# A change to a kernel

A Trainium2 kernel in Tile. Each change is traced through the code before it is run; then its result is given, and at the end why.

## The inputs

From the reference program:

~~~python
D_MODEL = 1024
BATCH = 1
SEQ = 256
DEPTH = 1
N_HEADS = 16
HEAD_DIM = 64
ATTN_WIDTH = N_HEADS * HEAD_DIM
MOBA_BLOCK = 256
MOBA_TOPK = 3
MOBA_QBLOCK = 32
SSD_EXPAND = 2
SSD_INNER = SSD_EXPAND * D_MODEL
SSD_HEAD_DIM = 64
SSD_HEADS = SSD_INNER // SSD_HEAD_DIM
SSD_GROUPS = 8
SSD_STATE = 128
SSD_CONV = 4
SSD_CHUNK = 256
SSD_GN = SSD_GROUPS * SSD_STATE
SSD_CONV_CH = SSD_INNER + 2 * SSD_GN
PEER_HEADS = 8
PEER_NKEYS = 128
PEER_EXPERTS = PEER_NKEYS * PEER_NKEYS
PEER_QDIM = 256
PEER_TOPK = 16
PEER_TBLOCK = 128
N_BRANCH = 2
EPS = 1e-6
IN_COLS = 3 * ATTN_WIDTH + SSD_INNER + SSD_CONV_CH + SSD_HEADS + N_BRANCH * D_MODEL
DEPTH_2 = 2
GRID_W = 64
CTX_LEN = 256
NA_HEADS = 8
NA_HEAD_DIM = 64
NA_WIDTH = NA_HEADS * NA_HEAD_DIM
NA_KH = 8
NA_KW = 16
HG_HEADS = 4
HG_KEY_DIM = 128
HG_VAL_DIM = 128
HG_KEY = HG_HEADS * HG_KEY_DIM
HG_VAL = HG_HEADS * HG_VAL_DIM
HG_CHUNK = 32
D_FF = 2816
CONV_W = 3
N_EVEN = (DEPTH_2 + 1) // 2
N_ODD = DEPTH_2 // 2
def setup_inputs(seed=0):
    out = dict(first_inputs(seed))
    for name, value in second_inputs(seed + 1).items():
        if name != "x":
            out[name + "_2"] = value
    return out
def setup_inputs(seed=0):
    import zlib
    import numpy as np
    out = dict(_drawn_inputs(seed))
    spreads = {}
    factors = {'norm1_g': 2.905,
     'q_norm_g': 8.0,
     'k_norm_g': 8.0,
     'conv_b': 3.471,
     'ssd_norm_g': 4.97,
     'norm2_g': 8.0,
     'ctx_2': 2.689,
     'norm_mix_w_2': 5.177,
     'norm_ffn_w_2': 6.795,
     'na_rpb_2': 8.0,
     'hg_lb_logits_2': 8.0,
     'hg_norm_w_2': 8.0,
     'od_conv_b_2': 64.0,
     'ffn_conv_b_2': 8.0,
     'final_norm_w_2': 8.149,
     'd_skip': 3.729}
    for name, (base, spread) in spreads.items():
        noise = np.random.default_rng([zlib.crc32(name.encode()), seed]).standard_normal(out[name].shape)
        drawn = base * np.exp(spread * noise) if base else spread * noise
        out[name] = __import__('jax').numpy.asarray(drawn.astype(out[name].dtype))
    for name, factor in factors.items():
        out[name] = (out[name] * factor).astype(out[name].dtype)
    return out
~~~

## The kernel

This version passes the check below. Parts that the changes do not touch are left out, as marked.

~~~python
import itertools
from contextlib import ExitStack
import numpy as np
import concourse.bass as bass
from concourse import mybir
F32 = mybir.dt.float32
F32R = mybir.dt.float32r
BF = mybir.dt.bfloat16
I32 = mybir.dt.int32
U32 = mybir.dt.uint32
AF = mybir.ActivationFunctionType
OP = mybir.AluOpType
AX = mybir.AxisListType
D = 1024
T = 256
EPS = 1e-6
NEG = -1e30
FF = 2816
def constants():
# ... lines 20 to 24 left out
    same = (i[:, None] // 32) == (i[None, :] // 32)
# ... lines 26 to 38 left out
    c = dict(
        ident=np.eye(128, dtype=np.float32), alibi=alibi, causal=causal,
# ... lines 41 to 46 left out
def program(tc, I, out, C, taps=None, upto=99):
    nc = tc.nc
    taps = taps or {}
    V, S, G, P, Q = nc.vector, nc.scalar, nc.gpsimd, nc.tensor, nc.sync
# ... lines 51 to 54 left out
    cst = top.enter_context(tc.tile_pool(name="cst", bufs=1, reuse_waits="tile"))
    psp = top.enter_context(tc.tile_pool(name="psp", bufs=2, space=bass.MemoryType.PSUM))
    stream = top.enter_context(tc.tile_pool(name="stream", bufs=3, reuse_waits="tile"))
# ... lines 58 to 60 left out
        def tile(self, *a, **k):
            return self.pool.tile(*a, **k)
    wrk = _W()
    mm_tags = [("mm",), 0]
    def ps_mm(shape=(128, 256)):
        mm_tags[1] += 1
        tag = mm_tags[0][mm_tags[1] % len(mm_tags[0])]
        return psp.tile(list(shape), F32, name=tag, bufs=4 if tag == "acc" else 2)
    def ps_tr(shape):
        return psp.tile(list(shape), F32, name="tr", bufs=2)
    def ps_acc(shape=(128, 512)):
        return psp.tile(list(shape), F32, name="acc", bufs=4)
    x0 = I["x"].rearrange("b (n p) d -> p (b n) d", p=128)
    ident = cst.tile([128, 128], F32, name="ident")
# ... lines 75 to 94 left out
    def load_stage(i, eng):
        st = wrk.tile([128, 128], F32, name="t256", bufs=3)
# ... lines 97 to 105 left out
    def put_stage(i, st, n):
        pt = ps_tr((128, 128))
        P.transpose(pt[:, :n], st[:n, :], ident[:n, :n])
        V.tensor_copy(cols[:, starts[i]:starts[i] + n], pt[:, :n])
    def col(name, i=0, n=1):
        key, idx = name.rstrip("0123456789"), name[len(name.rstrip("0123456789")):]
        stride = {"cw": (32,), "ab": (48, 8), "nm": (8,), "nf": (8,), "fw": (66, 22), "fb": (22,), "ow": (8,),
                  "lb": (8,)}.get(key, ())
        if name in colpos:
            key, idx = name, ""
        p = colpos[key] + sum(int(d) * w for d, w in zip(idx, stride)) + i
        return cols[:, p:p + n]
# ... lines 118 to 120 left out
    def prepare_cols():
        for w, nm_ in enumerate(("c", "cc")):
            S.activation(csil[:, w], col(nm_, 0, 8), AF.Tanh, scale=0.5)
            V.scalar_tensor_tensor(csil[:, w], csil[:, w], 1.0, col(nm_, 0, 8), op0=OP.add, op1=OP.mult)
            V.tensor_scalar(csil[:, w], csil[:, w], 0.5, None, op0=OP.mult)
        V.tensor_scalar(col("cw", 0, 128), col("cw", 0, 128), 0.5, None, op0=OP.mult)
        V.tensor_scalar(col("cb", 0, 32), col("cb", 0, 32), 0.5, None, op0=OP.mult)
    rowed = {slot: nc.dram_tensor(f"row_{slot}", (8, 128), F32, kind="Internal").ap()
             for slot in (0, 2, 3, 5, 6, 8, 9, 11, 12, "s0", "s1", "s2", "s3", "s4")}
    msc = cst.tile([128, 5, 8], F32, name="msc")
    mods = cst.tile([128, 14, 8], F32, name="mods")
    def ada(l, chunks, width, raws, accs, prods):
        rawc, prodc, accc = itertools.cycle(raws), itertools.cycle(prods), itertools.cycle(accs)
        for j, dests in chunks:
            acc_ = [next(accc) for _ in dests]
            for k in range(8):
                for o in range(0, D, width):
                    raw = next(rawc)
                    Q.dma_start(raw, I["ada_w_2"][l, k * 128:(k + 1) * 128, j * D + o:j * D + o + width])
                    for (slot, w), a in zip(dests, acc_):
                        a = a[:, o:o + width]
                        if k == 0:
                            S.activation(a, raw, AF.Copy, scale=csil[:, w, k:k + 1])
                        else:
                            t = next(prodc)
# ... lines 146 to 151 stand in the diff
                    for c in range(4):
# ... lines 153 to 158 stand in the diff
            pt = ps_tr((8, 128))
            P.transpose(pt, src, ident)
            row8 = cst.tile([8, 128], F32, name="row8", bufs=2)
            V.tensor_copy(row8, pt)
            Q.dma_start(rowed[slot], row8)
    def row(dst, slot):
        Q.dma_start(dst, bass.AP(tensor=rowed[slot].tensor, offset=0, ap=[[0, 128], [1, D]]))
# ... lines 166 to 168 left out
    after = []
    def held():
        st = ExitStack()
        for ins in after:
            st.enter_context(tc.issue_after(ins.ins))
        return st
    def split(raw, hi, lo, weights=False):
        S.activation(hi, raw, AF.Copy)
        eng = V
        if weights and pool_every[0]:
            pool_every[1] += 1
            eng = V if pool_every[1] % pool_every[0] else G
        eng.tensor_tensor(lo, raw, hi.bitcast(F32), op=OP.subtract)
    def mm3(ps, a, b, start, stop):
        ah, al = a
        bh, bl = b
        P.matmul(ps, ah, bh, start=start, stop=False)
        P.matmul(ps, ah, bl, start=False, stop=False)
        P.matmul(ps, al, bh, start=False, stop=stop)
    turns = {}
    def widen(pool=None, raw=0, parts=0):
        for kind, n in (("wraw", raw), ("whi", parts), ("wlo", parts)):
            turns[kind] = itertools.cycle([(stream, kind, 3)] * 3 + [(pool, kind + "x", n)] * n)
    widen()
    def buf(kind):
        pool, name, n = next(turns[kind])
        return pool.tile([128, 1024], F32 if kind == "wraw" else F32R, name=name, bufs=n)
    def unit(dram):
        raw = buf("wraw")
        if len(dram.shape) == 3:
            raw = raw[:, :dram.shape[1] * dram.shape[2]].rearrange("p (k c) -> p k c", k=dram.shape[1])
        Q.dma_start(raw, dram)
        return raw
    def hilo():
        return buf("whi"), buf("wlo")
    def load_up(W, c0, n=256):
        units = []
        for u in range(2):
            raw = unit(W[u * 512:u * 512 + 512, c0:c0 + n].rearrange("(k p) c -> p k c", p=128))
            hi, lo = (t[:, :4 * n].rearrange("p (k c) -> p k c", k=4) for t in hilo())
            with held():
                split(raw, hi, lo, True)
            units.append((hi, lo))
        return units
    def load_dn(W, k0, gate=None, n=2, bufs=()):
        units = []
        for u in range(n):
            raw = unit(W[(k0 + u) * 128:(k0 + u + 1) * 128])
            hi, lo = bufs[u] if u < len(bufs) else hilo()
            with held():
                if gate is not None:
                    G.tensor_tensor(raw, raw, gate, op=OP.mult)
                split(raw, hi, lo, gate is None)
            units.append((hi, lo))
        return units
    def up_T(units, cg, h, ps, k0=0, nk=8, start=True, stop=True):
        for k in range(nk):
            hi, lo = units[k // 4]
            cs = slice(cg * 128, cg * 128 + 128)
            mm3(ps, (hi[:, k % 4, cs], lo[:, k % 4, cs]), (h[0][:, k0 + k], h[1][:, k0 + k]),
                start and k == 0, stop and k == nk - 1)
    def up_N(units, tt, h, ps):
        for k in range(8):
            hi, lo = units[k // 4]
            ts = slice(tt * 128, tt * 128 + 128)
            mm3(ps, (h[0][:, k, ts], h[1][:, k, ts]), (hi[:, k % 4], lo[:, k % 4]), k == 0, k == 7)
    def down(units, hk, acc, start, stop, free=False, tts=(0, 1)):
        n = len(units)
        steps = [(tt, u, (0, 1)) for u in range(n) for tt in tts]
        if stop:
            steps = [(0, u, (0, 1)) for u in range(n)] + [(1, u, (hf,)) for hf in range(2) for u in range(n)]
        def emit():
            for tt, u, halves in steps:
                hi, lo = units[u]
                ts = slice(tt * 128, tt * 128 + 128)
                ah, al = hk[u][0][:, ts], hk[u][1][:, ts]
                st_, sp_ = start and u == 0, stop and u == n - 1
                for hf in halves:
                    fs = slice(hf * 512, hf * 512 + 512)
                    P.matmul(acc[tt][hf], ah, hi[:, fs], start=st_, stop=False, skip_group_check=free)
                    P.matmul(acc[tt][hf], ah, lo[:, fs], start=False, stop=False, skip_group_check=free)
                for hf in halves:
                    fs = slice(hf * 512, hf * 512 + 512)
                    P.matmul(acc[tt][hf], al, hi[:, fs], start=False, stop=sp_ and not free, skip_group_check=free)
        if stop:
            with tc.manual_schedule(engines={mybir.EngineType.PE}):
                emit()
        else:
            emit()
    def start_acc(acc, x, stop=False):
        for tt in range(2):
            for hf in range(2):
                P.matmul(acc[tt][hf], ident, x[:, tt, hf * 512:hf * 512 + 512], start=True, stop=stop)
    def new_acc():
        return [[ps_acc() for _ in range(2)] for _ in range(2)]
    def rsqrt(v, mul, add):
        n = v.shape[-1]
        V.tensor_scalar(v, v, mul, add, op0=OP.mult, op1=OP.add)
        t = wrk.tile([128, 2, n], F32, name=f"rq{n}")
        y = wrk.tile([128, n], F32, name=f"ry{n}")
        V.tensor_scalar(t[:, 0].bitcast(I32), v.bitcast(I32), 1, None, op0=OP.logical_shift_right)
        V.tensor_scalar(y.bitcast(I32), t[:, 0].bitcast(I32), -1.0, float(0x5F3759DF), op0=OP.mult, op1=OP.add)
        for it in range(3):
            V.scalar_tensor_tensor(t[:, 1], y, -0.5, y, op0=OP.mult, op1=OP.mult)
            V.tensor_tensor(t[:, 1], t[:, 1], v, op=OP.mult)
# ... lines 274 to 297 stand in the diff
                    P.transpose(pt[:, k], t[:, hf * 512 + k * 128:hf * 512 + k * 128 + 128], ident)
                ks = slice(4 * hf, 4 * hf + 4)
                last = [S.activation(h[0][:, ks, ts], pt, AF.Copy),
                        V.tensor_tensor(h[1][:, ks, ts], pt, h[0][:, ks, ts].bitcast(F32), op=OP.subtract)]
        after[:] = last
    def halves(x):
        return lambda tt, hf: x[:, tt, hf * 512:hf * 512 + 512]
    def nat_T(src, h, nchunk, scale=None):
        for c in range(nchunk):
            pt = ps_tr((128, 256))
            for tt in range(2):
                P.transpose(pt[:, tt * 128:tt * 128 + 128], src(tt, c), ident)
            if scale is None:
                S.activation(h[0][:, c], pt, AF.Copy)
                V.tensor_sub(h[1][:, c], pt, h[0][:, c].bitcast(F32))
            else:
                raw = wrk.tile([128, 256], F32, name="t256", bufs=3)
                S.activation(raw, pt, AF.Copy, scale=scale(c))
                V.tensor_copy(h[0][:, c], raw)
                V.tensor_sub(h[1][:, c], raw, h[0][:, c].bitcast(F32))
# ... lines 318 to 324 left out
    late = b1.enter_context(tc.tile_pool(name="late1", bufs=1, reuse_waits="tile"))
    mem = b1.enter_context(tc.tile_pool(name="mem1", bufs=1, reuse_waits="tile"))
    wrk.pool = b1.enter_context(tc.tile_pool(name="wrk1", bufs=2, reuse_waits="tile"))
    widen(b1.enter_context(tc.tile_pool(name="str1", bufs=1, reuse_waits="tile")), 2, 1)
    Win = I["w_in"][0]
    x = mem.tile([128, 4, D], F32, name="xs")
    warm(ones[:, 0:1])
    Q.dma_start(x[:, 0], x0[:, 0])
    nrow = x[:, 2]
    S.dma_start(nrow, bcast_row(I["norm1_g"], D))
    Q.dma_start(x[:, 1], x0[:, 1])
    st1, st2 = load_stage(0, S), load_stage(1, G)
    pool_every[0] = 3
    h1 = (mem.tile([128, 8, T], F32R, name="h1h"), mem.tile([128, 8, T], F32R, name="h1l"))
    norm_T(halves(x), h1, nrow)
    after.clear()
    tap("h1", h1[0].bitcast(F32))
    alibi = mem.tile([128, 384], F32, name="alibi")
    G.dma_start(alibi, C["alibi"])
    causf = wrk.tile([128, 128], F32, name="t256", bufs=3)
    G.dma_start(causf, C["causal"])
    caus = mem.tile([128, 128], BF, name="caus")
    V.tensor_copy(caus, causf)
    dtw = late.tile([128, 4 * D], F32, name="xdt")
    tri = dtw[:, 0:128]
    V.tensor_scalar(tri, causf, 1.0, 0.0, op0=OP.add, op1=OP.max)
    identb = mem.tile([128, 128], BF, name="identb")
    V.tensor_copy(identb, ident)
    self_ = wrk.tile([96, 32], F32, name="t256", bufs=3)
# ... lines 354 to 363 left out
    qkT = late.tile([128, 2, 8, T], F32, name="A16")
    vN = late.tile([128, 2, D], F32, name="B8")
    for which in range(2):
        qn = keep.tile([128, 2, D], F32, name="C8")
        r16 = wrk.tile([128, 2, 16], F32, name="r16")
        for pc in range(4):
            un = load_up(Win, which * D + pc * 256)
# ... lines 371 to 374 left out
                sq = wrk.tile([128, 256], F32, name="t256", bufs=3)
# ... lines 376 to 382 left out
        for tt in range(2):
# ... lines 384 to 393 left out
    for pc in range(4):
        un = load_up(Win, 2 * D + pc * 256)
        for tt in range(2):
# ... lines 397 to 402 left out
    def attention():
# ... lines 404 to 434 left out
        last = None
        for h in range(16):
            new = weights(h)
            if last:
                values(h - 1, *last)
            last = new
# ... lines 441 to 446 left out
    def dt_path():
        un = load_up(Win, 9 * D, 128)
        ps = ps_mm()
# ... lines 450 to 453 left out
        for tt in range(2):
# ... lines 455 to 459 left out
        S.activation(e, e, AF.Exp, scale=-1.0)
        V.tensor_scalar(z, z, 0.0, None, op0=OP.max)
        V.tensor_scalar(w2, e, 2.0, None, op0=OP.add)
        V.reciprocal(w2, w2)
        V.tensor_tensor(e, e, w2, op=OP.mult)
        V.tensor_tensor(w2, e, e, op=OP.mult)
# ... lines 466 to 469 left out
        V.tensor_tensor(p, p, e, op=OP.mult)
        V.scalar_tensor_tensor(flat(0), p, 2.0, z, op0=OP.mult, op1=OP.add)
# ... lines 472 to 475 left out
        pc = ps_tr((128, 64))
# ... lines 477 to 479 left out
        S.activation(flat(1), pc, AF.Copy, scale=-1.0)
        pt = ps_tr((32, T))
        for tt in range(2):
# ... lines 483 to 493 left out
    def conv_chunk(ps, ch):
        acc = wrk.tile([128, T], F32, name="cacc", bufs=3)
        S.activation(acc, ps, AF.Identity, scale=col("cw3", ch), bias=col("cb", ch))
# ... lines 497 to 504 left out
        for tt in range(2):
            P.transpose(pt[:, tt], acc[:, tt * 128:tt * 128 + 128], ident)
        th = wrk.tile([128, T], F32, name="t256", bufs=3).rearrange("p (t c) -> p t c", t=2)
# ... lines 508 to 510 left out
        for tt in range(2):
# ... lines 512 to 518 left out
    def conv_piece(pc):
        un = load_up(Win, 5 * D + pc * 256)
        for cg in range(2):
            ch = pc * 2 + cg
            ps = ps_mm()
            up_T(un, cg, h1, ps)
            acc = conv_chunk(ps, ch)
            if ch >= 16:
                th = wrk.tile([128, T], F32, name="t256", bufs=3)
# ... lines 528 to 532 left out
    def gate_piece(g, pc):
        un = load_up(Win, 9 * D + 32 + g * D + pc * 256)
        for cg in range(2):
# ... lines 536 to 538 left out
    def z_piece(pc):
        un = load_up(Win, 3 * D + pc * 256)
        for tt in range(2):
# ... lines 542 to 547 left out
    xdt = late.tile([128, 2, 2 * D], F32, name="xdt")
# ... lines 549 to 561 left out
    zN = late.tile([128, 2, 2 * D], F32, name="A16")
# ... lines 563 to 574 left out
        V.tensor_tensor(m, m, cbs, op=OP.mult)
# ... lines 576 to 582 left out
    def ssd_scan():
        yo = None
        for g in range(8):
# ... lines 586 to 596 left out
            for r in range(4):
                h = g * 4 + r
                new = decays(h, cbs)
# ... lines 600 to 605 left out
            if g % 2 == 1:
                fs = slice((g - 1) * 256, (g + 1) * 256)
                for tt in range(2):
                    V.tensor_tensor(xs[:, tt, fs], yo[tt], xs[:, tt, fs], op=OP.add)
                    V.tensor_tensor(xs[:, tt, fs], xs[:, tt, fs], zN[:, tt, fs], op=OP.mult)
                    ss = wrk.tile([128, 2], F32, name="ss2", bufs=4)
                    scr = wrk.tile([128, 256], F32, name="t256", bufs=3)
# ... lines 613 to 616 left out
                    for j in range(2):
                        js = slice((g - 1 + j) * 256, (g + j) * 256)
                        V.tensor_scalar(xs[:, tt, js], xs[:, tt, js], ss[:, j:j + 1], None, op0=OP.mult)
    Wao, Wso = I["w_attn_o"][0], I["w_ssd_o"][0]
    def branch_a(pc):
        un = load_up(Wao, pc * 256)
        for cg in range(2):
            c = pc * 2 + cg
            ps = ps_mm()
            up_T(un, cg, aT, ps)
            V.scalar_tensor_tensor(gT[:, 0, c], gT[:, 0, c], 1.0, ps, op0=OP.add, op1=OP.mult)
# ... lines 628 to 638 left out
    for pc in range(4):
# ... lines 640 to 645 left out
    tap("xdt", xdt)
# ... lines 647 to 649 left out
    yT = (late.tile([128, 16, T], F32R, name="xdt"), late.tile([128, 16, T], F32R, name="A16"))
    nat_T(lambda tt, c: xs[:, tt, c * 128:(c + 1) * 128], yT, 16, scale=lambda c: col("sg", c))
    mT = (late.tile([128, 8, T], F32R, name="aTh"), late.tile([128, 8, T], F32R, name="B8"))
    for pc in range(4):
        pss = [ps_mm(), ps_mm()]
        for kh in range(2):
            un = load_up(Wso[kh * D:(kh + 1) * D], pc * 256)
            for cg in range(2):
                up_T(un, cg, yT, pss[cg], k0=8 * kh, start=kh == 0, stop=kh == 1)
        for cg in range(2):
            c = pc * 2 + cg
            V.scalar_tensor_tensor(gT[:, 1, c], gT[:, 1, c], 1.0, pss[cg], op0=OP.add, op1=OP.mult)
            V.tensor_tensor(gT[:, 1, c], gT[:, 1, c], gT[:, 0, c], op=OP.add)
            V.tensor_copy(mT[0][:, c], gT[:, 1, c])
            V.tensor_sub(mT[1][:, c], gT[:, 1, c], mT[0][:, c].bitcast(F32))
    tap("mT", gT[:, 1])
    x1d = nc.dram_tensor("x1_scratch", (2, 128, D), F32, kind="Internal").ap()
    x = keep.tile([128, 2, D], F32, name="C8")
    Q.dma_start(x, x0)
# ... lines 669 to 679 stand in the diff
    half0 = ExitStack()
    A = [half0.enter_context(tc.tile_pool(name="half0", bufs=1, side="right", reuse_waits="tile")), big]
    A = [A[i].tile([128, 64, T], F32, name=f"A{i}") for i in range(2)]
    xh = (big.tile([128, 8, T], F32R, name="xnh"), big.tile([128, 8, T], F32R, name="xnl"))
    blk = lambda b: A[b // 64][:, b % 64]
# ... lines 685 to 689 left out
    for s_, nm in enumerate(("peer_keys1", "peer_keys2")):
        S.dma_start(kraw[:, s_], I[nm][0].rearrange("h k d -> k h d"))
    sl8 = flat(80, 12)
    nrow = sl8[:, 2 * D:3 * D]
    Q.dma_start(nrow, bcast_row(I["norm2_g"], D))
    norm_T(lambda tt, hf: acc[tt][hf], xh, nrow, scr=(sl8[:, 0:D], sl8[:, D:2 * D]), eps=4 * EPS)
    for tt in range(2):
        for hf in range(2):
            V.tensor_scalar(x[:, tt, hf * 512:hf * 512 + 512], acc[tt][hf], 0.5, None, op0=OP.mult)
        Q.dma_start(x1d[tt], x[:, tt])
    tap("x1", x)
    for h in range(8):
        pt = ps_tr((128, 256))
# ... lines 703 to 714 stand in the diff
            mm3(ps, (hi[:, ks], lo[:, ks]), (xh[0][:, k], xh[1][:, k]), k == 0, k == 7)
        qc = blk(62 + c % 2)
        S.activation(qc, ps, AF.Copy)
        pt = ps_tr((128, 256))
        for tt in range(2):
# ... lines 720 to 722 left out
    wk = keep.tile([128, 4 * D], BF, name="C8")
# ... lines 724 to 726 left out
    oas = itertools.cycle([wk[:, 2816:3840].rearrange("p (i t) -> p i t", t=8),
                           wrk.tile([128, 128, 8], BF, name="oa", bufs=1)])
# ... lines 729 to 731 left out
    def topk():
        for tt in range(2):
# ... lines 734 to 740 left out
            for h in range(8):
# ... lines 742 to 749 left out
                yield
                V.tensor_tensor(cand.rearrange("p (a b) -> p a b", a=16),
                                v[:, 2 * h].unsqueeze(2).to_broadcast([128, 16, 16]),
                                v[:, 2 * h + 1].unsqueeze(1).to_broadcast([128, 16, 16]), op=OP.add)
# ... lines 754 to 758 left out
                yield
# ... lines 760 to 794 left out
            yield
    def gates(half):
        hs = slice(half * 64, half * 64 + 64)
        for t0 in range(0, T, 8):
            ts = slice(t0, t0 + 8)
# ... lines 800 to 802 left out
            ob = wrk.tile([128, 3, 64, 8], BF, name="ob")
# ... lines 804 to 809 left out
            dst = A[half][:, :, ts]
            V.tensor_tensor(dst, dst, pg.rearrange("p t b -> p b t"), op=OP.mult)
            yield
    Ut, Vt = I["peer_u"][0], I["peer_v"][0]
    POOL_U = set(range(77, 128, 2))
    POOL_V = set(range(1, 64, 2))
    def u_trans(b):
        raw = unit(Ut[b * 128:(b + 1) * 128])
        hi, lo = hilo()
        pts = []
        for q in range(2):
            pt = ps_acc((128, 512))
            for k in range(4):
                P.transpose(pt[:, k * 128:k * 128 + 128], raw[:, (4 * q + k) * 128:(4 * q + k) * 128 + 128], ident)
            pts.append(pt)
        for q in range(2):
            qs = slice(q * 512, q * 512 + 512)
            S.activation(hi[:, qs], pts[q], AF.Copy)
            if b in POOL_U:
                S.activation(raw[:, qs], pts[q], AF.Copy)
                G.tensor_tensor(lo[:, qs], raw[:, qs], hi[:, qs].bitcast(F32), op=OP.subtract)
            else:
                V.tensor_sub(lo[:, qs], pts[q], hi[:, qs].bitcast(F32))
        return hi, lo
    def u_blocks(b0, b1_):
        for b in range(b0, b1_):
            hi, lo = ut.pop(b)
            if b < 127:
                ut[b + 1] = u_trans(b + 1)
            ps = ps_mm()
            for k in range(8):
                ks = slice(k * 128, k * 128 + 128)
# ... lines 842 to 851 stand in the diff
        for b in range(b0, b1_):
            vs = vt.pop(b)
            if b < 127:
                vt[b + 1] = v_split(b + 1)
            wh = wrk.tile([128, T], F32R, name="wwh", bufs=2)
            wl = wrk.tile([128, T], F32R, name="wwl", bufs=2)
            split(blk(b), wh, wl)
            down([vs], [(wh, wl)], acc, False, b == 127)
            yield
    def both(*gens):
        live = [iter(g) for g, _ in gens]
        cnt = [0.0] * len(gens)
        while live:
# ... lines 865 to 869 left out
            yield
    ut, vt = {0: u_trans(0)}, {}
# ... lines 872 to 884 left out
    tap("iT", iT)
    g0 = gates(0)
    for i, _ in enumerate(u_blocks(76, 128)):
        if i * 32 // 50 > (i - 1) * 32 // 50:
# ... lines 889 to 899 stand in the diff
    for i, _ in enumerate(v_blocks(0, 64)):
        if i % 2:
            next(g1, None)
        if i % 5 in (1, 3):
            next(ada1, None)
    half0.close()
    def scales(i, slot, w):
        V.scalar_tensor_tensor(msc[:, i], mods[:, slot], 1.0, col(w, 0, 8), op0=OP.add, op1=OP.mult)
        to_row(f"s{i}", msc[:, i])
    st = ExitStack()
# ... lines 910 to 933 stand in the diff
    scales(3, 10, "nf1")
    b2.close()
    b3 = ExitStack()
    class Pools:
        def __init__(self, st, first=None, theirs="", **names):
            self.pools = {k: st.enter_context(tc.tile_pool(name=k, bufs=1, reuse_waits="tile")) for k in names}
            self.names = {n: k for k, ns in names.items() for n in ns.split()}
            self.pools[""] = first
            self.names.update((n, "") for n in theirs.split())
# ... lines 943 to 951 stand in the diff
        def __init__(self, *loads):
            self.loads, self.got = loads, {}
        def __getitem__(self, i):
            if i not in self.got:
                self.got[i] = self.loads[i]()
            return self.got[i]
    class Stage:
        def __init__(self, n, ups, down_, slots):
            self.n, self.ups, self.down_, self.slots = n, ups, down_, slots
            self.units = self.load(0)
        def load(self, g):
            W, cs = self.ups
            return Units(*[lambda c=c: load_up(W, c + g * 256) for c in cs],
                         lambda: load_dn(self.down_, 2 * g, self.grow))
# ... lines 966 to 972 left out
        def run(self, after_=None):
            h = (mem.tile([128, 8, T], F32R, name="hh"), mem.tile([128, 8, T], F32R, name="hl"))
            norm_T(lambda tt, hf: acc[tt][hf], h, self.r[:, 0], self.r[:, 1])
            last = None
            for g in range(self.n):
                hids = []
# ... lines 979 to 997 stand in the diff
            self.l = l
            super().__init__(FF // 256, (I["ffn_w_up_2"][l], (0, FF)), I["ffn_w_down_2"][l], slots)
        def make(self, un, h, cg, ch):
# ... lines 1001 to 1007 stand in the diff
            V.tensor_tensor(a, ps, a, op=OP.mult)
            return a
    class Mixer(Stage):
        def __init__(self, slots):
            super().__init__(4, (I["od_w_in_2"][0], (D, 2 * D, 0)), I["od_w_out_2"][0], slots)
        def make(self, un, h, cg, ch):
# ... lines 1014 to 1020 stand in the diff
            a = wrk.tile([128, T], F32, name="ca", bufs=3)
            conv3(a, c, "ow", "ob", ch)
            ps = ps_mm()
            up_T(un[2], cg, h, ps)
            V.tensor_tensor(a, ps, a, op=OP.mult)
            return a
    ffn0, mix1, ffn1 = Ffn(0, ("s1", 3, 5)), Mixer(("s2", 6, 8)), Ffn(1, ("s3", 9, 11))
    mem = Pools(st, early, "cnak cnav civ n8 hch hcl grow", mem="", last="hh hl")
# ... lines 1029 to 1041 stand in the diff
    V.tensor_tensor(lbc[:, 1], col("lb1", 0, 8), lbc[:, 2], op=OP.subtract)
    S.activation(lbc[:, 0:2], lbc[:, 0:2], AF.Exp)
    V.tensor_tensor(lbc[:, 1], lbc[:, 1], lbc[:, 0], op=OP.add)
    V.reciprocal(lbc[:, 1], lbc[:, 1])
    V.tensor_tensor(lbc[:, 0], lbc[:, 0], lbc[:, 1], op=OP.mult)
    V.tensor_scalar(lbc[:, 1], lbc[:, 0], -0.5, 0.5, op0=OP.mult, op1=OP.add)
    V.tensor_scalar(lbc[:, 2], lbc[:, 0], 0.5, -0.5, op0=OP.mult, op1=OP.add)
# ... lines 1049 to 1051 left out
    G.dma_start(rmask, C["rowmask"])
    win = mt([128, 64], "win")
    G.dma_start(win, C["win"])
    resets = mt([128, 1536], "resets", BF)
    rf = Ff[:, 0:2].rearrange("p a b -> p (a b)")[:, 0:1536]
    G.dma_start(rf, C["resets"])
    V.tensor_copy(resets, rf)
    mdir = [mt([128, 128], "mfwd", I32), mt([128, 128], "mbwd", I32)]
    G.dma_start(mdir[0], C["mfwd"])
    G.dma_start(mdir[1], C["mbwd"])
    nw = mt([128, 512], "nw")
    G.dma_start(nw, bcast_row(I["hg_norm_w_2"], 512))
    V.tensor_scalar(nw, nw, 0.5, None, op0=OP.mult)
# ... lines 1065 to 1068 left out
    for d in range(2):
        for i in range(2):
            G.memset(atb[d][i], 0.0)
            G.memset(tots[d][i], NEG)
    naq, nak, cnak = mt([128, 4, T], "naq"), mt([128, 4, T], "nak"), mt([128, 4, T], "cnak")
# ... lines 1074 to 1077 left out
    mixn = mem.tile([128, 2, D], F32, name="n8")
    def copy_T(dst, scale=1.0):
        def put(ps, i):
            S.activation(dst[:, i], ps, AF.Copy, scale=scale)
        return put
    def gate_T(d, which):
        def put(ps, i):
            o = F[:, d, i // 2, which, i % 2]
            S.activation(o, ps, AF.Tanh, scale=0.5)
            j = d * 4 + i
            V.tensor_scalar(o, o, lbc[:, 2, j:j + 1], lbc[:, 1, j:j + 1], op0=OP.mult, op1=OP.add)
        return put
    def silu(o, ps):
        S.activation(o, ps, AF.Tanh, scale=0.5)
        V.scalar_tensor_tensor(o, o, 1.0, ps, op0=OP.add, op1=OP.mult)
    def ev_in(c0, puts, natural=False):
        for pc in range(2):
            un = load_up(Wev, c0 + pc * 256)
            for hsrc, put in puts:
                for u in range(2):
                    ps = ps_mm()
                    if natural:
                        up_N(un, u, hsrc, ps)
                        put(ps, u, slice(pc * 256, pc * 256 + 256))
                    else:
                        up_T(un, u, hsrc, ps)
                        put(ps, pc * 2 + u)
                yield
# ... lines 1106 to 1110 left out
    def nattn():
        base = I["na_rpb_2"]
        def load_bias(hd):
            raw = wrk.tile([128, 2, 256], F32, name="braw", bufs=1)
            for tt in range(2):
                for rr in range(2):
                    r = 2 * tt + rr
                    src = bass.AP(tensor=base.tensor, offset=base.offset + hd * 465 + (7 - r) * 31 - 48,
                                  ap=[[1, 64], [31, 4], [1, 64]])
                    G.dma_start(raw[rr * 64:rr * 64 + 64, tt].rearrange("p (r c) -> p r c", r=4), src)
            bias = wrk.tile([128, 2, 256], F32, name="bias")
# ... lines 1122 to 1152 left out
        last, bias = None, load_bias(0)
        for hd in range(8):
            nb = load_bias(hd + 1) if hd < 7 else None
            for tt in range(2):
                new = weights(hd, tt, bias)
                if last:
                    values(*last)
                last = new
                yield
            bias = nb
        values(*last)
    LF, KD = {}, {}
    def logs(d):
        LF[d] = mem.tile([128, 2, 2, 2, T], F32, name=("lf", "hch")[d])
        S.activation(LF[d].rearrange("p a b c t -> p (a b c t)"), F[:, d].rearrange("p a b c t -> p (a b c t)"), AF.Ln,
                     scale=-1.0, bias=1.0)
# ... lines 1169 to 1185 left out
        V.tensor_tensor(flat3(e), flat3(e), flat3(kk), op=OP.mult)
# ... lines 1187 to 1193 left out
        for which, dst in enumerate((kdl, kdc)):
# ... lines 1195 to 1214 left out
    def hgrn(mixH):
        def states(hd, d):
# ... lines 1217 to 1220 left out
            for tt in range(2):
                ts = slice(tt * 128, tt * 128 + 128)
# ... lines 1223 to 1229 left out
            for vh in range(2):
                vs = slice(hd * 128 + vh * 64, hd * 128 + vh * 64 + 64)
# ... lines 1232 to 1241 left out
                V.tensor_tensor_scan(sv, et, pm, 0.0, op0=OP.mult, op1=OP.add)
                st_.append(sv.rearrange("p (v n) -> p n v", n=8))
            return hd, d, at_, st_, qe
        oN, ivm = {}, {}
        def by_chunk(hd):
            ivm[hd] = []
            for tt, name in enumerate(("s", "pT")):
                t = wrk.tile([128, 512], F32, name=name).rearrange("p (v n) -> p v n", n=4)
                G.tensor_tensor(t, iv[:, tt, hd * 128:hd * 128 + 128].unsqueeze(2).to_broadcast([128, 128, 4]),
                                rmask.unsqueeze(1).to_broadcast([128, 128, 4]), op=OP.mult)
                ivm[hd].append(t)
        def outputs(hd, d, at_, st_, qe):
            if d == 0:
                oN[hd] = ps_mm((128, 2, 128))
# ... lines 1256 to 1260 left out
                for n in range(8):
                    tt, i = n // 4, n % 4
                    P.matmul(o[32 * i:32 * i + 32, tt, vh * 64:vh * 64 + 64], qe[:, n * 32:n * 32 + 32],
                             st_[vh][:, 7 - n if d else n], start=False, stop=d == 1 and vh == 1 and n == 7,
                             skip_group_check=True, tile_position=(0, 32 * i))
# ... lines 1266 to 1272 stand in the diff
            cs = slice(hd * 128, hd * 128 + 128)
            ms = slice(512 + hd * 128, 640 + hd * 128)
            for tt in range(2):
                V.scalar_tensor_tensor(mixn[:, tt, ms], o[:, tt], ss[:, tt:tt + 1], gN[:, tt, cs], op0=OP.mult, op1=OP.mult)
        last = None
        by_chunk(0)
        for hd in range(4):
            if hd < 3:
                by_chunk(hd + 1)
            for d in range(2):
                if hd % 2 == 0:
                    queries(d, hd // 2)
                new = states(hd, d)
                if last:
                    outputs(*last)
                    if d == 0:
                        nat_T(lambda tt, c: mixn[:, tt, (4 + hd - 1) * 128:(4 + hd) * 128],
                              [t[:, hd - 1:hd] for t in mixH], 1)
                last = new
                yield
# ... lines 1293 to 1299 stand in the diff
    na, pr = nattn(), prep()
    units = itertools.chain(
        ev_in(2048, [(hc, gate_T(0, 1)), (h, gate_T(0, 0))]),
        ev_in(3072, [(hc, copy_N(civ)), (h, copy_N(iv))], True),
        ev_in(2560, [(hc, gate_T(1, 1)), (h, gate_T(1, 0))]),
        ev_in(1536, [(h, lambda ps, i: silu(hq[:, i], ps))]),
        ev_in(3584, [(h, gate_N)], True))
    hg = mixA = None
    for i, _ in enumerate(units):
# ... lines 1309 to 1312 left out
        if i == 11:
            for _ in na:
                pass
            mixA = (mt([128, 4, T], "naq", F32R), mt([128, 4, T], "nak", F32R))
            mixH = (mt([128, 4, T], "cnak", F32R), mt([128, 4, T], "cnav", F32R))
            hg = hgrn(mixH)
        if i == 14:
            nat_T(lambda tt, c: mixn[:, tt, c * 128:(c + 1) * 128], mixA, 4)
        if i >= 14:
            next(hg)
    Weo = I["ev_w_out_2"][0]
    ua = load_dn(Weo, 0, grow, 4)
    acc = [None, None]
    def out_att(tt):
        acc[tt] = [ps_acc(), ps_acc()]
        for hf in range(2):
            P.matmul(acc[tt][hf], ident, x[:, tt, hf * 512:hf * 512 + 512], start=True, stop=True)
        for u in range(4):
            down(ua[u:u + 1], [(mixA[0][:, u], mixA[1][:, u])], acc, False, False, True, (tt,))
            yield
    o0 = out_att(0)
    for i, _ in enumerate(hg):
        if i < 6:
            next(o0, None)
        if i == 2:
            hh2, hl2 = mt([128, 2, D], "hh", F32R), mt([128, 2, D], "hl", F32R)
            ub = load_dn(Weo, 4, grow, 4, [(hh2[:, 0], hl2[:, 0]), (hh2[:, 1], hl2[:, 1])])
# ... lines 1340 to 1347 stand in the diff
    mem = Pools(st, mem="")
    wrk.pool = st.enter_context(tc.tile_pool(name="wrk5", bufs=2, reuse_waits="tile"))
    widen(st.enter_context(tc.tile_pool(name="str5", bufs=1, reuse_waits="tile")), 3, 7)
    fw = mem.tile([128, D], F32, name="fw")
    S.dma_start(fw, bcast_row(I["final_norm_w_2"], D))
    ffn0.rows()
    ffn0.run(mix1)
    mix1.run(ffn1)
# ... lines 1356 to 1362 stand in the diff
            (Q, S)[hf].dma_start(out.rearrange("b (n p) d -> n p (b d)", p=128)[tt][:, fs], scr[:, fs])
    st.close()
    b3.close()
    top.close()
def kernel(**inputs):
# ... lines 1368 to 1371 left out
    arrays, I, C = {}, {}, {}
    for group, prefix, aps in ((inputs, "in_", I), (constants(), "const_", C)):
        for name, a in group.items():
            a = lay_out(name, a)
            arrays[prefix + name] = a
            aps[name] = nc.dram_tensor(prefix + name, a.shape, mybir.dt.from_np(a.dtype), kind="ExternalInput").ap()
    out = nc.dram_tensor("out_0", (1, T, D), F32, kind="ExternalOutput").ap()
    with tile.TileContext(nc, schedule_with_timeline_sim=True) as tc:
        program(tc, I, out, C)
    r = run_bass_kernel_spmd(nc, [arrays], core_ids=[0])
    return r.results[0]["out_0"]
~~~

## The check

Each version is built for the chip and then run in the instruction-level simulator with its race detector on. The run must end, and the outputs must be finite and agree with the reference within bounds. A version can fail by a data race, a semaphore race, a deadlock, NaN or inf, wrong values, a read of memory that it has not written, or a refusal by the build. The simulator fills memory that was never written with NaN and refuses most reads of bytes that still belong to an earlier tile. Tile gives a tile its slot at its first write; tiles of one tag take their slots in the order in which the code first writes them, while other ready work may be reordered; a deadlock over slots is found when the kernel is built.

## Change 1, to the kernel above

~~~diff
--- before.py
+++ after.py
@@ -146,6 +146,7 @@
                             S.activation(t, raw, AF.Copy, scale=csil[:, w, k:k + 1])
                             G.tensor_tensor(a, a, t, op=OP.add)
                     yield
+            yield
             for (slot, w), a in zip(dests, acc_):
                 for q in range(2):
                     pt = ps_tr((128, 4, 128))
@@ -153,6 +154,8 @@
                         P.transpose(pt[:, c], a[:, (4 * q + c) * 128:(4 * q + c) * 128 + 128], ident)
                     V.tensor_reduce(mods[:, slot, 4 * q:4 * q + 4], pt, axis=AX.X, op=OP.add)
                 V.tensor_tensor(mods[:, slot], mods[:, slot], col(f"ab{l}{j}", 0, 8), op=OP.add)
+            yield
+            for slot, w in dests:
                 to_row(slot, mods[:, slot])
     def to_row(slot, src):
         if slot in rowed:
@@ -274,24 +277,28 @@
             V.scalar_tensor_tensor(v if it == 2 else y, t[:, 1], 1.5, y, op0=OP.add, op1=OP.mult)
     def warm(src):
         S.activation(wrk.tile([128, 1], F32, name="warm"), src, AF.Sqrt, scale=0.0, bias=ones[:, 0:1])
-    def rms_rstd(src, scr, eps=EPS):
+    def rms_rstd(src, eps=EPS):
         ss = wrk.tile([128, 2], F32, name="ss", bufs=4)
         for hf in range(2):
-            S.activation(scr[:, hf * 512:hf * 512 + 512], src(hf), AF.Square, accum_out=ss[:, hf:hf + 1])
+            S.activation(wrk.tile([128, 512], BF, name="junk"), src(hf), AF.Square, accum_out=ss[:, hf:hf + 1])
         V.tensor_scalar(ss[:, 0:1], ss[:, 0:1], 1.0 / D, eps, op0=OP.mult, op1=OP.add)
         S.activation(ss[:, 1:2], ss[:, 1:2], AF.Sqrt, scale=1.0 / D, bias=ss[:, 0:1])
         V.reciprocal(ss[:, 1:2], ss[:, 1:2])
         return ss[:, 1:2]
     def norm_T(src, h, scale, shift=None, scr=None, eps=EPS):
+        fs = [slice(0, 512), slice(512, 1024)]
         for tt in range(2):
             ts = slice(tt * 128, tt * 128 + 128)
             t = scr[tt] if scr else wrk.tile([128, D], F32, name="scr")
-            rs = rms_rstd(lambda hf: src(tt, hf), t, eps)
+            if shift is not None:
+                for hf in range(2):
+                    V.tensor_tensor(t[:, fs[hf]], src(tt, hf), scale[:, fs[hf]], op=OP.mult)
+            rs = rms_rstd(lambda hf: src(tt, hf), eps)
             for hf in range(2):
-                fs = slice(hf * 512, hf * 512 + 512)
-                last = V.scalar_tensor_tensor(t[:, fs], src(tt, hf), rs, scale[:, fs], op0=OP.mult, op1=OP.mult)
-                if shift is not None:
-                    (G, V)[hf].tensor_tensor(t[:, fs], t[:, fs], shift[:, fs], op=OP.add)
+                if shift is None:
+                    V.scalar_tensor_tensor(t[:, fs[hf]], src(tt, hf), rs, scale[:, fs[hf]], op0=OP.mult, op1=OP.mult)
+                else:
+                    V.scalar_tensor_tensor(t[:, fs[hf]], t[:, fs[hf]], rs, shift[:, fs[hf]], op0=OP.mult, op1=OP.add)
             for hf in range(2):
                 pt = ps_tr((128, 4, 128))
                 for k in range(4):
@@ -669,11 +676,23 @@
     acc = new_acc()
     V.tensor_scalar(x, x, 2.0, None, op0=OP.mult)
     start_acc(acc, x)
-    for k0 in range(0, 8, 2):
+    extra = [late.tile([128, 4, D], F32R, name=n) for n in ("xdt", "A16")]
+    tail = load_dn(I["w_out"][0], 4, None, 4, [(extra[0][:, u], extra[1][:, u]) for u in range(4)])
+    for k0 in (0, 2):
         un = load_dn(I["w_out"][0], k0)
-        down(un, [(mT[0][:, k0 + u], mT[1][:, k0 + u]) for u in range(2)], acc, False, k0 == 6)
+        down(un, [(mT[0][:, k0 + u], mT[1][:, k0 + u]) for u in range(2)], acc, False, False)
+    widen()
+    Wq = I["w_peer_q"][0]
+    def q_unit(c):
+        raw = unit(Wq[:, c * 128:(c + 1) * 128].rearrange("(k p) c -> p k c", p=128)).rearrange("p k c -> p (k c)")
+        hi, lo = hilo()
+        with held():
+            split(raw, hi, lo)
+        return hi, lo
+    qu = [q_unit(0), q_unit(1)]
+    warm(mT[0][:, 7, T - 1:].bitcast(F32))
+    down(tail, [(mT[0][:, 4 + u], mT[1][:, 4 + u]) for u in range(4)], acc, False, True)
     b1.close()
-    widen()
     b2 = ExitStack()
     big = b2.enter_context(tc.tile_pool(name="big", bufs=1, reuse_waits="tile"))
     wrk.pool = b2.enter_context(tc.tile_pool(name="wrk2", bufs=2, reuse_waits="tile"))
@@ -703,12 +722,8 @@
         for s_ in range(2):
             P.transpose(pt[:, s_ * 128:s_ * 128 + 128], kraw[:, s_, h], ident)
         S.activation(kT[:, 2 * h:2 * h + 2].rearrange("p c k -> p (c k)"), pt, AF.Copy)
-    Wq = I["w_peer_q"][0]
     for c in range(16):
-        raw = unit(Wq[:, c * 128:(c + 1) * 128].rearrange("(k p) c -> p k c", p=128)).rearrange("p k c -> p (k c)")
-        hi, lo = hilo()
-        with held():
-            split(raw, hi, lo)
+        hi, lo = qu.pop(0) if qu else q_unit(c)
         ps = ps_mm()
         for k in range(8):
             ks = slice(k * 128, k * 128 + 128)
@@ -842,10 +857,11 @@
                 mm3(ps, (hi[:, ks], lo[:, ks]), (xh[0][:, k], xh[1][:, k]), k == 0, k == 7)
             S.activation(blk(b), ps, AF.Gelu)
             yield
+    last_hi = [None]
     def v_split(b):
         raw = unit(Vt[b * 128:(b + 1) * 128])
         hi, lo = hilo()
-        S.activation(hi, raw, AF.Copy)
+        last_hi[0] = S.activation(hi, raw, AF.Copy)
         (G if b in POOL_V else V).tensor_tensor(lo, raw, hi.bitcast(F32), op=OP.subtract)
         return hi, lo
     def v_blocks(b0, b1_):
@@ -889,11 +905,12 @@
             next(g0, None)
     for _ in g0:
         pass
-    xx = big.tile([128, 2, D], F32, name="xnh")
-    Q.dma_start(xx, x1d.rearrange("n p d -> p n d"))
+    xx = [unit(x1d[tt]) for tt in range(2)]
+    vt[0] = v_split(0)
     acc = new_acc()
-    start_acc(acc, xx)
-    vt[0] = v_split(0)
+    for tt in range(2):
+        for hf in range(2):
+            P.matmul(acc[tt][hf], ident, xx[tt][:, hf * 512:hf * 512 + 512], start=True, stop=False)
     at, pt_ = big.tile([128, 2, D], F32, name="xnh"), big.tile([128, 2, D], F32, name="xnl")
     ada1 = ada(1, [(j, [(6 + j, 0)]) for j in range(6)], D, [pt_[:, 0], pt_[:, 1]], [at[:, 0]], [at[:, 1]])
     g1 = gates(1)
@@ -910,24 +927,26 @@
     early = st.enter_context(tc.tile_pool(name="early", bufs=1, side="right", reuse_waits="tile"))
     F = early.tile([128, 2, 2, 2, 2, T], F32, name="F")
     Ff = F.rearrange("p a b c d t -> p (a b c d t)").rearrange("p (n d) -> p n d", d=D)
-    scales(0, 1, "nm0")
-    scales(1, 4, "nf0")
-    scales(4, 13, "nm0")
     cx = early.tile([128, 2, D], F32, name="n8")
     Q.dma_start(cx, I["ctx_2"].rearrange("b (n p) d -> p (b n) d", p=128))
     hc = (early.tile([128, 8, T], F32R, name="hch"), early.tile([128, 8, T], F32R, name="hcl"))
     def context():
         row(Ff[:, 2], "s4")
         row(Ff[:, 3], 12)
-        norm_T(halves(cx), hc, Ff[:, 2], Ff[:, 3], scr=(Ff[:, 0], Ff[:, 1]))
+        with tc.issue_after(last_hi[0].ins):
+            norm_T(halves(cx), hc, Ff[:, 2], Ff[:, 3], scr=(Ff[:, 0], Ff[:, 1]))
         after.clear()
         row(Ff[:, 2], "s0")
         row(Ff[:, 3], 0)
     for i, _ in enumerate(v_blocks(64, 128)):
         if i % 5 in (1, 3):
             next(ada1, None)
+        if i in (4, 6, 8):
+            scales(*((0, 1, "nm0"), (1, 4, "nf0"), (4, 13, "nm0"))[i // 2 - 2])
         if i == 20:
             context()
+    Wev = I["ev_w_in_2"][0]
+    first = [load_up(Wev, 512)]
     for _ in ada1:
         pass
     scales(2, 7, "nm1")
@@ -943,9 +962,10 @@
         def tile(self, shape, dt, name):
             return self.pools[self.names.get(name, "mem")].tile(shape, dt, name=name)
     def conv3(dst, src, wn, bn, ch):
-        S.activation(dst, src, AF.Identity, scale=col(wn + "1", ch), bias=col(bn, ch))
+        first = S.activation(dst, src, AF.Identity, scale=col(wn + "1", ch), bias=col(bn, ch))
         V.scalar_tensor_tensor(dst[:, 1:], src[:, :T - 1], col(wn + "0", ch), dst[:, 1:], op0=OP.mult, op1=OP.add)
         V.scalar_tensor_tensor(dst[:, :T - 1], src[:, 1:], col(wn + "2", ch), dst[:, :T - 1], op0=OP.mult, op1=OP.add)
+        return first
     def hid_tiles():
         return (wrk.tile([128, T], F32R, name="hdh", bufs=6), wrk.tile([128, T], F32R, name="hdl", bufs=6))
     class Units:
@@ -979,19 +999,21 @@
                 for cg in range(2):
                     hd = hid_tiles()
                     a = self.make(self.units, h, cg, 2 * g + cg)
+                    if g == 0 and cg == 0:
+                        after[:] = [self.mark]
                     split(a, hd[0], hd[1])
                     hids.append(hd)
                 new = self.units[len(self.ups[1])], hids
-                if g:
+                if 0 < g < self.n - 1:
                     down(*last, acc, False, False, True)
-                elif after_:
+                elif after_ and g == 0:
                     after_.rows()
-                last = new
+                last = new if g < self.n - 1 else (last[0] + new[0], last[1] + new[1])
                 self.units = self.load(g + 1)
             if after_:
                 after_.units[0]
                 after_.units[1]
-            warm(last[1][1][0][:, 0:1].bitcast(F32))
+            warm(last[1][3][0][:, 0:1].bitcast(F32))
             down(*last, acc, False, True, True)
     class Ffn(Stage):
         def __init__(self, l, slots):
@@ -1001,7 +1023,7 @@
             ps = ps_mm()
             up_T(un[0], cg, h, ps)
             a = wrk.tile([128, T], F32, name="ca", bufs=3)
-            conv3(a, ps, f"fw{self.l}", f"fb{self.l}", ch)
+            self.mark = conv3(a, ps, f"fw{self.l}", f"fb{self.l}", ch)
             S.activation(a, a, AF.Gelu)
             ps = ps_mm()
             up_T(un[1], cg, h, ps)
@@ -1014,7 +1036,7 @@
             ps = ps_mm()
             up_T(un[0], cg, h, ps)
             c = wrk.tile([128, T], F32, name="cc", bufs=3)
-            S.activation(c, ps, AF.Copy)
+            self.mark = S.activation(c, ps, AF.Copy)
             ps = ps_mm()
             up_T(un[1], cg, h, ps)
             V.tensor_tensor(c, ps, c, op=OP.mult)
@@ -1029,13 +1051,13 @@
     wrk.pool = st.enter_context(tc.tile_pool(name="wrk4", bufs=2, reuse_waits="tile"))
     widen(st.enter_context(tc.tile_pool(name="str4", bufs=1, reuse_waits="tile")), 1, 1)
     h = (mem.tile([128, 8, T], F32R, name="hh"), mem.tile([128, 8, T], F32R, name="hl"))
+    first.append(load_up(Wev, 768))
     norm_T(lambda tt, hf: acc[tt][hf], h, Ff[:, 2], Ff[:, 3], scr=(Ff[:, 0], Ff[:, 1]))
     x = keep.tile([128, 2, D], F32, name="C8")
     for tt in range(2):
         for hf in range(2):
             V.tensor_copy(x[:, tt, hf * 512:hf * 512 + 512], acc[tt][hf])
     tap("x2", x)
-    Wev = I["ev_w_in_2"][0]
     lbc = wrk.tile([128, 3, 8], F32, name="lbc", bufs=1)
     V.tensor_tensor(lbc[:, 2], col("lb0", 0, 8), col("lb1", 0, 8), op=OP.max)
     V.tensor_tensor(lbc[:, 0], col("lb0", 0, 8), lbc[:, 2], op=OP.subtract)
@@ -1266,7 +1288,7 @@
             if d == 0:
                 return
             ss = wrk.tile([128, 2], F32, name="ss4")
-            scr = wrk.tile([128, 256], F32, name="t256", bufs=3)
+            scr = wrk.tile([128, 512], BF, name="junk")
             for tt in range(2):
                 S.activation(scr[:, 0:128], o[:, tt], AF.Square, accum_out=ss[:, tt:tt + 1])
             rsqrt(ss, 1.0 / 128, 4 * EPS)
@@ -1293,7 +1315,13 @@
         outputs(*last)
         yield
         nat_T(lambda tt, c: mixn[:, tt, 896:1024], [t[:, 3:4] for t in mixH], 1)
-    for g in (ev_in(512, [(hc, copy_T(cnak)), (h, copy_T(nak))]), ev_in(0, [(h, copy_T(naq, 0.125))]),
+    for hsrc, put in ((hc, copy_T(cnak)), (h, copy_T(nak))):
+        for pc in range(2):
+            for u in range(2):
+                ps = ps_mm()
+                up_T(first[pc], u, hsrc, ps)
+                put(ps, pc * 2 + u)
+    for g in (ev_in(0, [(h, copy_T(naq, 0.125))]),
               ev_in(1024, [(hc, copy_N(cnav)), (h, copy_N(nav))], True)):
         for _ in g:
             pass
@@ -1340,8 +1368,11 @@
         if i == 6:
             for _ in itertools.chain(o0, out_att(1)):
                 pass
-    for u in range(4):
-        down(ub[u:u + 1], [(mixH[0][:, u], mixH[1][:, u])], acc, False, u == 3, True)
+    widen()
+    ffn0.units[0]
+    warm(mixn[:, 1, D - 1:])
+    for u in (0, 2):
+        down(ub[u:u + 2], [(mixH[0][:, u + v], mixH[1][:, u + v]) for v in range(2)], acc, False, u == 2, True)
     tap("mixn", mixn)
     st.close()
     st = ExitStack()
@@ -1356,7 +1387,7 @@
     ffn1.run()
     for tt in range(2):
         scr = wrk.tile([128, D], F32, name="scr")
-        rs = rms_rstd(lambda hf: acc[tt][hf], scr)
+        rs = rms_rstd(lambda hf: acc[tt][hf])
         for hf in range(2):
             fs = slice(hf * 512, hf * 512 + 512)
             V.scalar_tensor_tensor(scr[:, fs], acc[tt][hf], rs, fw[:, fs], op0=OP.mult, op1=OP.mult)
~~~

### Trace

1. Hunks in order.
 - `ada`: two extra yields per chunk, and `to_row` moves after the second.
 - `rms_rstd`/`norm_T`: squares go to a BF tile `junk` [128,512]. With a shift, `t = src*scale` comes first, then `t*rs+shift`.
 - `w_out`: the last four row blocks load into `late` tags `xdt` and `A16`. `widen()` and two `q_unit` loads move before `b1.close()`.
 - Wq loop: `qu.pop(0) if qu else q_unit(c)`.
 - `v_split`: keeps its activation in `last_hi`.
 - `xx`: two `wraw` units instead of `xnh`.
 - `scales` 0, 1, 4 move into `v_blocks`. `context` gains an `issue_after`. `first` loads w_in columns 512 and 768 early.
 - `conv3`/`run`: a `mark`, and a merged last `down` of four units.
 - `outputs`: `junk` instead of `t256`.
 - The `ev_in(512)` pass becomes an explicit loop over `first`.
 - End of the mixer: `widen()`, `ffn0.units[0]`, `warm`, and pairs in `down`. The final norm follows the new signature.

2. `ada`. Each chunk of `ada1` now yields 10 times, so its six chunks yield 60. `v_blocks(0, 64)` and `v_blocks(64, 128)` each advance `ada1` 26 times, 52 in all. Is the remainder lost? `for _ in ada1: pass` drains it before `scales(2, 7, "nm1")`. Where layer 0's generator is driven is left out. Closed on the printed lines.

3. Norm. `t[:, fs[hf]]` is written by `V.tensor_tensor` from one PSUM (or SBUF) source and one SBUF row. It is then multiplied by `rs` and added to `shift`. Algebraically this is src·scale·rs+shift, as before. The VectorE limit of one PSUM tensor input is kept. `accum_out` is an F32 column; the Trainium skill says the accumulator adds the fp32 results, so the BF destination costs no precision there. `junk` is never read. `junk` takes 2×1024 bytes per work pool, and the pool totals cannot be formed.

4. `w_out`. `extra` is [128,4,1024] F32R, 16 KiB, the size of the `yT` tile of the same tag, [128,16,256]. All reads of `yT` precede in code. Products: k0=0 and 2 cover blocks 0..3, and `tail` covers `mT[:, 4..7]`. `start_acc` starts the groups, and only the tail has stop. In the tail, the steps for tt=0 run u=0..3 with both halves, then tt=1 by half; `sp_` falls at u=3. `warm` reads `mT[0][:,7,T-1:]`, written by `V.tensor_copy(mT[0][:, c], ...)`. Sound.

5. `q_unit`. After `widen()` both units take slots of `stream`, which outlives b1. The loop pops unit 0 at c=0, unit 1 at c=1, and builds c=2 onwards through c=15. Indices agree.

6. `xx`. Two `wraw` units and `v_split(0)` make three raws, in three slots if b2 does not widen. `v_split(1)` waits for one of those three slots, and the xx matmuls wait only on `acc` slots freed by the last `u_blocks`. No cycle. `x1d[tt]` was written by `Q.dma_start(x1d[tt], x[:, tt])`.

7. `scales` at i=4, 6, 8 gives indices 0, 1, 2 of the tuple. `context` at i=20 reads rows `s4` and `s0`, both written by then. `last_hi[0]` is set before. Closed.

8. `first`, slot count. In b2, `widen()` leaves `whi` = `[(stream, "whi", 3)] * 3` only, as printed. `load_up(Wev, 512)` makes two units, hence two live `whi` and two live `wlo` in `stream`. `v_split(127)`'s slot comes free after `down`. Then `widen(str4, 1, 1)` restarts the cycle as stream, stream, stream, str4. `load_up(Wev, 768)` takes the first two turns, both `stream`. Its u=0 takes the third slot. Its u=1 would be a fourth live tile in three slots. The extra `whix` slot is reached only on the fourth turn.

9. Does the fourth tile get a slot? It waits for a release of `first[0]` (u=0 or 1) or `first[1]` u=0. The loop is `for hsrc, put in ((hc, ...), (h, ...))`, inside it `for pc in range(2)`, inside it `for u in range(2)`. The order is hc/pc0, hc/pc1, h/pc0, h/pc1. `first[0]` is last read in h/pc0, and `first[1]` u=0 in h/pc1. hc/pc1 needs `first[1]` u=1 for k=4..7, through `units[k // 4]`.

10. Can h/pc0 overtake hc/pc1? The scheduler may reorder ready work, so code order alone is not a cycle; PSUM slots decide. `ps_mm()` takes tag `mm` with bufs 2 while `mm_tags = [("mm",), 0]` holds. hc/pc0's two tiles are freed by their `put`. hc/pc1 u=0 and u=1 are the next two `mm` tiles, and both must be first written before h/pc0's. Each runs k=0..3 and then stops for the missing unit, holding both slots. h/pc0 has no third `mm` slot. So unit waits for h/pc0, h/pc0 waits for `mm`, and `mm` waits for the unit: a cycle.

11. What could break it? If a left-out line has set `mm_tags[0]` so that `mm` and `acc` alternate, hc/pc1 holds one `mm` and one `acc`, h/pc0 gets the others, and the wait resolves. No printed line sets it. `Ffn.run` keeps all four `acc` banks live while calling `ps_mm`, so by then the tag must be `mm` alone. The lines between that and this loop are partly left out, which leaves some doubt.

12. The like case in Ffn. `ffn0.units[0]` holds two stream slots; after `widen(str5, 3, 7)` `units[1]` again asks stream twice, so its u=1 waits for `units[0]`. cg=0's first ps is freed by `conv3`, its second blocks in one `mm` slot, and cg=1's `up_T(un[0], ...)` takes the other. That finishes `units[0]` and frees the slot. No cycle.

13. Last `down`: at g=n-1, `last` joins two groups, four `hids` pairs in six buffers. `last[1][3]` exists. The next stage's loads may wait, but the final `down` does not depend on them. The closing pairs u=0 and 2 cover `mixH` 0..3.

14. Ranking. The only fault found is the slot cycle of steps 8 to 10, on `whi` and equally on `wlo`. With the printed tag setting it holds on every schedule and would be found when the kernel is built. The unseen tag setting is the one way out. The forecast is a deadlock over slots.

Verdict before the run: it deadlocks (chance of passing: 40 in 100).

### Result

The version deadlocked.

~~~text
DeadlockException: Deadlock detected!
Tile whi_18070 (needed by I-18072, InstActivation from kernel.py::179) is waiting for a slot of tag 'whi' (without tag= or offset=, a tile's tag is its name) of pool 'stream' (bufs=3); all of that tag's slots are held by whi_17988, whi_17994, whi_18064.
Tile wraw_18461 (needed by I-18462, InstDMACopy from kernel.py::203) is waiting for a slot of tag 'wraw' (without tag= or offset=, a tile's tag is its name) of pool 'stream' (bufs=3); all of that tag's slots are held by wraw_18068, wraw_18391, wraw_18455.
Tile mm_18287 (needed by I-18288, InstMatmult from kernel.py::188) is waiting for a slot of tag 'mm' (without tag= or offset=, a tile's tag is its name) of pool 'psp' (bufs=2); all of that tag's slots are held by mm_18235, mm_18261.
Tile wrawx_18757 (needed by I-18758, InstDMACopy from kernel.py::203) is waiting for a slot of tag 'wrawx' (without tag= or offset=, a tile's tag is its name) of pool 'str4' (bufs=1); all of that tag's slots are held by wrawx_18525.
Tile whix_18527 (needed by I-18529, InstActivation from kernel.py::179) is waiting for a slot of tag 'whix' (without tag= or offset=, a tile's tag is its name) of pool 'str4' (bufs=1); all of that tag's slots are held by whix_18399.
Tile braw_19095 (needed by I-19096, InstDMACopy from kernel.py::1142) is waiting for a slot of tag 'braw' (without tag= or offset=, a tile's tag is its name) of pool 'wrk4' (bufs=1); all of that tag's slots are held by braw_18986.
Tile bias_18991 (needed by I-18992, InstTensorTensor from kernel.py::1144) is waiting for a slot of tag 'bias' (without tag= or offset=, a tile's tag is its name) of pool 'wrk4' (bufs=2); all of that tag's slots are held by bias_18822, bias_18829.
If the tiles on a line above must be live at the same time, raise bufs= for their tag or give some of them another tag.
  line 1410, in kernel: with tile.TileContext(nc, schedule_with_timeline_sim=True) as tc:
~~~

## Trying a fix

Steps 8 to 10 found it: `whi_18070` is `first[1]`'s second unit, `whi_17988`, `whi_17994` and `whi_18064` the three before it, and `mm_18287` the accumulator held off by two stalled ones. A repair must finish `first[0]` before any accumulator needs `first[1]`; interchanging the loops does so.

~~~diff
--- before.py
+++ after.py
@@ -1316,6 +1316,6 @@
         yield
         nat_T(lambda tt, c: mixn[:, tt, 896:1024], [t[:, 3:4] for t in mixH], 1)
-    for hsrc, put in ((hc, copy_T(cnak)), (h, copy_T(nak))):
-        for pc in range(2):
+    for pc in range(2):
+        for hsrc, put in ((hc, copy_T(cnak)), (h, copy_T(nak))):
             for u in range(2):
                 ps = ps_mm()
~~~

With `pc` outermost, both `hc` and `h` use `first[0]` before either touches `first[1]`. The norm that makes `h` takes `tr` banks and no weight slot, so it can run; two `whi` and two `wlo` slots then come free for the waiting unit. No tile is added. `ffn0.units[0]` followed by `units[1]` also asks for four stream slots, but its accumulators let `units[0]` finish. The later stages, never scheduled to the end before, remain the risk. Chance of passing: 77 in 100.

The patched version passed the check.

The run confirms that pieces outermost break the wait: a cure. `hc` with the second piece now waits for `h`, and that piece's last unit is not split ahead. "A repair must finish `first[0]`" is too strong: a fourth live slot, which `widen` could give by taking the `whix` turn earlier, would also do. The patched version was not run on a chip.

## Why change 1 failed

The rule that decides it comes from the code and the message: when all slots of a tag are held, its next tile waits until one of the tiles in them is released, and a release needs every reader to finish.

The kernel before the change had the same `widen`, but `ev_in` loaded one column piece, ran it against `hc` and `h`, and then went on. No reader of one piece had to wait behind an output that needed the next.

On a chip. The build stops while the instructions are being ordered, so no program exists and nothing reaches a chip.

The trace in hindsight. Steps 8 to 10 decided it and hold. The failing run removes the doubt of step 11, "No printed line sets it": the outputs that wait there ask for tag `mm` with bufs=2. Step 6 rested on left-out lines too, with "if b2 does not widen"; the patched version's pass shows no fault there. The recount agrees: 60 yields with 26 + 26 taken, 16 KiB per `extra` tile, four pairs in six buffers.

To carry over. When a change loads a second weight group before the last reader of the first, count the live tiles per tag from the actual turn order of the buffer cycle, and check whether the first group's last reader can get an output slot while the second group is still not fully loaded.
